# A change to a kernel

A Trainium2 kernel in Tile. Each change is traced through the code before it is run; then its result is given, and at the end why.

## The inputs

From the reference program:

~~~python
D_MODEL = 1024
BATCH = 1
SEQ = 512
DEPTH = 2
MEM_LEN = 256
EPS = 1e-6
NEG_INF = -1e30
FORCE_SCORE = 1e4
CONV_CH = 512
CONV_WIDTH = 31
NSA_HEADS = 8
NSA_KV_GROUPS = 2
NSA_HEAD_DIM = 64
CMP_BLOCK = 32
CMP_STRIDE = 16
CMP_HIDDEN = 256
SLC_BLOCK = 64
N_SELECT = 16
WINDOW = 512
NSA_QBLOCK = 64
MLA_HEADS = 4
Q_RANK = 384
KV_RANK = 256
QK_NOPE = 128
QK_ROPE = 64
V_DIM = 128
ROPE_THETA = 10000.0
ATTN_QBLOCK = 128
REL_BUCKETS = 32
REL_MAX_DIST = 128
XATTN_HEADS = 4
XATTN_HEAD_DIM = 128
FFN_HIDDEN = -(-8 * D_MODEL // (3 * 256)) * 256
IN_SIZES = (2 * CONV_CH, NSA_HEADS * NSA_HEAD_DIM, 6 * NSA_KV_GROUPS * NSA_HEAD_DIM, 3 * NSA_HEADS, Q_RANK, KV_RANK, QK_ROPE, 3 * D_MODEL)
IN_COLS = 2 * CONV_CH + NSA_HEADS * NSA_HEAD_DIM + 6 * NSA_KV_GROUPS * NSA_HEAD_DIM + 3 * NSA_HEADS + Q_RANK + KV_RANK + QK_ROPE + 3 * D_MODEL
kernel_name = 'hybrid_conformer_nsa_mla_block'
~~~

The reference program's inputs, by name, type and shape:

~~~text
x: float32 [1, 512, 1024]
mem: float32 [1, 256, 1024]
positions: int32 [1, 512]
rel_bias: float32 [32, 8]
norm_mix: float32 [2, 1024]
norm_xattn: float32 [2, 1024]
norm_mem: float32 [2, 1024]
norm_ffn: float32 [2, 1024]
norm_final: float32 [1024]
w_in: float32 [2, 1024, 6104]
conv_w: float32 [2, 31, 512]
conv_b: float32 [2, 512]
conv_ln_g: float32 [2, 512]
conv_ln_b: float32 [2, 512]
w_branch_conv: float32 [2, 512, 1024]
cmp_pos_k: float32 [2, 32, 64]
cmp_w1_k: float32 [2, 2048, 256]
cmp_b1_k: float32 [2, 256]
cmp_w2_k: float32 [2, 256, 64]
cmp_pos_v: float32 [2, 32, 64]
cmp_w1_v: float32 [2, 2048, 256]
cmp_b1_v: float32 [2, 256]
cmp_w2_v: float32 [2, 256, 64]
w_branch_nsa: float32 [2, 512, 1024]
mla_norm_q: float32 [2, 384]
mla_norm_kv: float32 [2, 256]
w_uq: float32 [2, 384, 768]
w_ukv: float32 [2, 256, 1024]
w_branch_mla: float32 [2, 512, 1024]
w_out: float32 [2, 1024, 1024]
w_xq: float32 [2, 1024, 512]
w_xkv: float32 [2, 1024, 1024]
w_xo: float32 [2, 512, 1024]
w_gate_up: float32 [2, 1024, 5632]
w_down: float32 [2, 2816, 1024]
~~~

## The kernel

This version passes the check below. Parts that the changes do not touch are left out, as marked.

~~~python
import math
from contextlib import ExitStack
import concourse.bass as bass
import concourse.tile as tile
from concourse import mybir
from concourse._compat import with_exitstack
F32 = mybir.dt.float32
F32R = mybir.dt.float32r
I32 = mybir.dt.int32
AF = mybir.ActivationFunctionType
OP = mybir.AluOpType
PSUM = bass.MemoryType.PSUM
DRAM = bass.MemoryType.DRAM
L = 2
T = 512
D = 1024
NT = T // 128
KD = D // 128
MEM = 256
EPS = 1e-6
NEG = -1e30
CH = 512
TAPS = 31
# ... lines 24 to 27 left out
Z_A, Z_B, Z_Q = 0, 512, 1024
Z_KC, Z_VC, Z_KS, Z_VS, Z_KW, Z_VW = 1536, 1664, 1792, 1920, 2048, 2176
Z_G, Z_CQ, Z_CKV, Z_KR = 2304, 2328, 2712, 2968
Z_M = 3032
def pieces(value, bits, n):
    out = []
    for _ in range(n - 1):
# ... lines 35 to 41 left out
def kernel_body(ctx, tc, x, mem, positions, rel_bias, norm_mix, norm_xattn, norm_mem, norm_ffn, norm_final,
# ... lines 43 to 46 left out
                      c_ident, c_flip, c_onehot, c_freq, out, dbg=None):
    nc = tc.nc
    cst = ctx.enter_context(tc.tile_pool(name="cst", bufs=1))
# ... lines 50 to 57 stand in the diff
    def bank(tag, name=None):
        return ps.tile([128, 512], F32, name=name or f"ps_{tag}", tag=tag, bufs=PBUFS[tag])
    def f(ap):
        return ap.bitcast(F32)
    def mm3(o, lh, ll, rh, rl, start, stop):
        nc.tensor.matmul(o, lh, rh, start=start, stop=False)
        nc.tensor.matmul(o, lh, rl, start=False, stop=False)
        nc.tensor.matmul(o, ll, rh, start=False, stop=stop)
    def hilo(hi, lo, src, scale=None):
        if scale is None:
            nc.scalar.copy(hi, src)
            nc.vector.tensor_tensor(lo, src, f(hi), op=OP.subtract)
        else:
            nc.scalar.activation(hi, src, AF.Copy, scale=scale)
            nc.vector.scalar_tensor_tensor(lo, src, scale, f(hi), op0=OP.mult, op1=OP.subtract)
    def load(parts):
        raw = new("raw", (128, 2048))
        for view, src in parts(raw):
            nc.sync.dma_start(view, src)
        return raw
    def unit(src, shape):
        n = math.prod(shape)
        h = new("wh", (128, 1024), F32R)
        l = new("wl", (128, 1024), F32R)
        names = " ".join("abc"[:len(shape)])
        kw = dict(zip("abc", shape))
        hv = h[:, :n].rearrange(f"p ({names}) -> p {names}", **kw) if len(shape) > 1 else h[:, :n]
        lv = l[:, :n].rearrange(f"p ({names}) -> p {names}", **kw) if len(shape) > 1 else l[:, :n]
        hilo(hv, lv, src)
# ... lines 87 to 93 stand in the diff
    def fm_blocks(w, cols, kt):
        per = 2048 // (kt * 128)
        for i in range(0, len(cols), per):
            c = cols[i:i + per]
            n = len(c)
            def parts(raw):
                rv = raw[:, :kt * n * 128].rearrange("p (k c) -> p k c", k=kt)
                j = 0
                while j < n:
                    e = j + 1
                    while e < n and c[e] == c[e - 1] + 128:
                        e += 1
                    yield (rv[:, :, j * 128:e * 128],
                           w[:, c[j]:c[j] + (e - j) * 128].rearrange("(k p) c -> p k c", p=128))
                    j = e
            raw = load(parts)
# ... lines 110 to 115 stand in the diff
            for k in range(kt):
                xh, xl = xs(k)
                mm3(o[:, c0:c1], wh[:, k, :], wl[:, k, :], xh[:, c0:c1], xl[:, c0:c1], k == 0, k == kt - 1)
    ident = cst.tile([128, 128], F32, name="ident")
# ... lines 120 to 122 left out
    mhalf = cst.tile([128, 8], F32, name="mhalf")
# ... lines 124 to 127 left out
    bd = dr.tile([2, 128, 4, 512], F32, name="bd")
# ... lines 129 to 139 left out
    def rstd_of(ss, n):
# ... lines 141 to 143 left out
        else:
            nc.vector.tensor_scalar(r[:, 0:1], ss[:, 0:1], EPS, None, op0=OP.add)
        nc.gpsimd.tensor_tensor(r[:, 1:2], r[:, 0:1], mhalf[:, 0:1], op=OP.pow)
        return r[:, 1:2]
    def norm_rows(halves, g):
# ... lines 149 to 155 stand in the diff
        for i, xh in enumerate(halves):
            nc.vector.scalar_tensor_tensor(hn[i], xh, r, g[:, i * 512:(i + 1) * 512], op0=OP.mult, op1=OP.mult)
        return hn
    def turn(src, n):
        tp = bank("t")
# ... lines 161 to 163 left out
    def norm_to_hT(halves, g, t):
        for i, h in enumerate(norm_rows(halves, g)):
            tp = turn(h, 4).rearrange("p (k c) -> p k c", k=4)
            hilo(hTh[:, 4 * i:4 * i + 4, t * 128:(t + 1) * 128], hTl[:, 4 * i:4 * i + 4, t * 128:(t + 1) * 128], tp)
    def show(name, ap, view=None):
        if dbg is not None and name in dbg:
            dst = dbg[name] if view is None else view(dbg[name])
            nc.gpsimd.dma_start(dst, ap)
# ... lines 172 to 174 left out
    def rotary_tables():
        pi = cst.tile([128, NT], I32, name="pos_i")
        nc.scalar.dma_start(pi, positions.rearrange("o (t p) -> p (o t)", p=128))
        fq = cst.tile([128, 32], F32, name="freq")
# ... lines 179 to 186 stand in the diff
        for e in (17, 6, 0):
            period = 2.0 * math.pi * 2.0 ** e
            nc.vector.tensor_scalar(k, a, 1.0 / period, magic, op0=OP.mult, op1=OP.add)
            nc.vector.tensor_scalar(k, k, magic, None, op0=OP.subtract)
# ... lines 191 to 207 left out
        for c0, c1 in ((0, 512), (512, NBIAS)):
# ... lines 209 to 223 left out
    seen = cst.tile([128, 1], F32, name="seen")
# ... lines 225 to 230 left out
        units = list(units) if tail is None else units
        held = []
# ... lines 233 to 263 left out
    def mix(l, x_src, g_mix, x_now):
        W = w_in[l]
# ... lines 266 to 268 left out
        for i, vec in enumerate((conv_b, conv_ln_g, conv_ln_b)):
            nc.scalar.dma_start(v1[i * 4:i * 4 + 4, 128:256], vec[l].rearrange("(m p) -> m p", p=128))
        for i, vec in enumerate((cmp_pos_k, cmp_pos_v)):
# ... lines 272 to 282 left out
        vT = new("vT", (128, 176))
        nc.vector.tensor_scalar(vT[:, 0:124], tv[:, 0:124], 0.5, None, op0=OP.mult)
        nc.vector.tensor_copy(vT[:, 124:173], tv[:, 124:173])
        cw = vT[:, 0:124].rearrange("p (m j) -> p m j", m=4)
        cb, lg, lb = vT[:, 124:128], vT[:, 128:132], vT[:, 132:136]
# ... lines 288 to 294 stand in the diff
            w = sum(c1 - c0 for c0, c1 in cols)
            for k0 in range(0, KD, 4):
                def parts(raw):
                    rv = raw[:, :4 * w].rearrange("p (k c) -> p k c", k=4)
# ... lines 299 to 303 left out
                rv = load(parts)[:, :4 * w].rearrange("p (k c) -> p k c", k=4)
                for k in range(0, 4, 2):
                    h, lo = unit(rv[:, k:k + 2, :], (2, w))
                    yield [(k0 + k + i, h[:, i, :], lo[:, i, :]) for i in range(2)]
# ... lines 308 to 314 stand in the diff
            nc.vector.tensor_tensor(d4[:, :, 0, :], s4[:, :, 1, :],
                                    nsinT[:, t, None, :].to_broadcast([128, n, 32]), op=OP.mult)
            nc.vector.tensor_tensor(d4[:, :, 1, :], s4[:, :, 0, :],
                                    sinT[:, t, None, :].to_broadcast([128, n, 32]), op=OP.mult)
# ... lines 319 to 331 left out
        tp = bank("t")
        for t in range(NT):
            nc.tensor.transpose(tp[0:64, t * 128:(t + 1) * 128], krot[:, t * 64:(t + 1) * 64], ident)
# ... lines 335 to 343 stand in the diff
            nc.gpsimd.memset(u[:, 0:TAPS - 1], 0.0)
            th = new("ca", name="th")
            nc.scalar.activation(th, p, AF.Tanh, scale=0.5)
            nc.vector.scalar_tensor_tensor(u[:, TAPS - 1:], th, 1.0, pa, op0=OP.add, op1=OP.mult)
            c = new("ca", name="ca")
            us[m] = c
            tc.cur_priority += 100000
            nc.vector.tensor_scalar(c, u[:, 0:T], cw[:, m, 0:1], cb[:, m:m + 1], op0=OP.mult, op1=OP.add)
# ... lines 352 to 359 stand in the diff
        sq = []
# ... lines 361 to 367 stand in the diff
            hilo(lat[i][0], lat[i][1], p, gl[:, i:i + 1])
            if i in (2, 4):
                if i == 2:
                    means = bank("mm")
# ... lines 372 to 376 left out
                sq = []
        cqT, ckvT = lat[:3], lat[3:]
        rst = new("rst", (128, 16))
        nc.vector.tensor_scalar(rst[:, 8:16], means[:, 0:8], EPS, None, op0=OP.add)
# ... lines 381 to 394 stand in the diff
                                 w_ukv[l].rearrange("(k p) c -> p k c", p=128))])
        rv = raw.rearrange("p (k h c) -> p k h c", k=2, h=4)
        wkh = new("wh", (128, 1024), F32R), new("wl", (128, 1024), F32R)
        wvh = new("wh", (128, 1024), F32R), new("wl", (128, 1024), F32R)
        for k in range(2):
            for w, c0 in ((wkh, 0), (wvh, 128)):
                hilo(w[0][:, k * 512:(k + 1) * 512].rearrange("p (h c) -> p h c", h=4),
                     w[1][:, k * 512:(k + 1) * 512].rearrange("p (h c) -> p h c", h=4), rv[:, k, :, c0:c0 + 128])
        for h in range(4):
            p = bank("mm")
            for k in range(2):
# ... lines 406 to 412 stand in the diff
            p = bank("mm")
            s = slice(t * 128, (t + 1) * 128)
# ... lines 415 to 420 left out
        raw = load(lambda raw: [(raw[:, k * 256:(k + 1) * 256].rearrange("p (h c) -> p h c", h=4),
# ... lines 422 to 424 left out
        for t in range(NT):
            p = bank("mm")
            s = slice(t * 128, (t + 1) * 128)
# ... lines 428 to 434 stand in the diff
        qpe = [None] * 4
        for m in range(2):
            tp = bank("mm")
# ... lines 438 to 443 left out
        for h0 in range(0, 4, 2):
            raw = load(lambda raw: [(raw[:, k * 256:(k + 1) * 256].rearrange("p (h c) -> p h c", h=2),
                                     wq[:, k, h0:h0 + 2, 0:128]) for k in range(3)])
            wn = unit(raw[:, 0:768].rearrange("p (k c) -> p k c", k=3), (3, 256))
            for h in range(h0, h0 + 2):
                p = bank("mm")
                c = slice((h - h0) * 128, (h - h0 + 1) * 128)
                for k in range(3):
# ... lines 452 to 465 stand in the diff
                S = bank("s")
                o = S[:, 0:n]
                nc.tensor.matmul(o, qn[h][0][:, q], kn[h][0][:, 0:n], start=True, stop=False)
                nc.tensor.matmul(o, qn[h][0][:, q], kn[h][1][:, 0:n], start=False, stop=False)
# ... lines 470 to 476 stand in the diff
                                               scalar=-NEG, op0=OP.add, op1=OP.min, accum_out=s[:, 0:1])
                nc.scalar.activation(p[:, 0:n], p[:, 0:n], AF.Exp, bias=s[:, 0:1], scale=-1.0, accum_out=s[:, 1:2])
# ... lines 479 to 484 stand in the diff
                for i in range(j, NT):
                    nc.tensor.transpose(tp[:, i * 128:(i + 1) * 128], P[i][:, j * 128:(j + 1) * 128], ident)
# ... lines 487 to 509 stand in the diff
                        o = slice(q * 64, q * 64 + 64)
                        base = p[r]
                        view = bass.AP(tensor=base.tensor, offset=base.offset + q,
                                       ap=[list(base.ap[0]), [2, 16], [16, NCMP]])
                        nc.vector.tensor_tensor(xv[o], view, pos2[i][o][:, :, None].to_broadcast([64, 16, NCMP]),
                                                op=OP.add)
                    hilo(xt[:, 0, :, g * NCMP:(g + 1) * NCMP], xt[:, 1, :, g * NCMP:(g + 1) * NCMP], xv)
                X.append(xt)
            elif i < 4:
                for g in range(2):
                    K2[i - 2][g] = (new("op", dt=F32R), new("op", dt=F32R))
                    stack_k(K2[i - 2][g][0], K2[i - 2][g][1], p, g == 1)
            else:
                for o in range(2):
                    h = 2 * (i - 4) + o
                    Q2[h] = new("op", dt=F32R)
                    stack_q(Q2[h], p, o == 1, 0.125)
        kc = new("kc", (128, 2, 2, 32), F32R)
        nc.vector.memset(f(kc), 0.0)
        vc = new("vc", (32, 2, 128), F32R)
        nc.vector.memset(f(vc), 0.0)
        def w2_parts(w, reps):
            def parts(raw):
                rv = raw[:, :reps * 128].rearrange("p (k r c) -> p k r c", k=2, r=reps)
                for r in range(reps):
# ... lines 535 to 573 stand in the diff
                o = bank("s")
                for k in range(2):
                    mm3(o[:, 0:n], w2k[0][:, k, :], w2k[1][:, k, :], hT[:, 0, k, 0:n], hT[:, 1, k, 0:n],
                        k == 0, k == 1)
                ov = o[:, 0:n].rearrange("p (g c) -> p g c", g=2)
                hilo(kc[:, 0, :, 0:NCMP], kc[:, 1, :, 0:NCMP], ov)
            else:
                raw2 = load(w2_parts(cmp_w2_v[l], 1))
                w2v = unit2(raw2[:, 0:128].rearrange("p (k c) -> p k c", k=2), (2, 64))
                o = bank("s")
                for g in range(2):
                    c = slice(g * NCMP, (g + 1) * NCMP)
                    for k in range(2):
                        mm3(o[0:NCMP, g * 64:(g + 1) * 64], hT[:, 0, k, c], hT[:, 1, k, c], w2v[0][:, k, :],
# ... lines 588 to 709 stand in the diff
                    continue
                nc.vector.scalar_tensor_tensor(gt, gt, 1.0, y, op0=OP.add, op1=OP.mult)
                nc.vector.tensor_tensor(acc[m], acc[m], gt, op=OP.add)
# ... lines 713 to 753 stand in the diff
            raw = load(lambda raw: [(raw.rearrange("p (k c) -> p k c", k=2),
                                     w[k0 * 128:(k0 + 2) * 128, :].rearrange("(k p) c -> p k c", p=128))])
# ... lines 756 to 758 left out
    def residual(acts, kt, w, xs, after, tail=2):
        tags = ("t", "t", "s", "s", "mm", "mm", "mm", "pv")
        accs = [bank(tag) for tag in tags]
        held = []
        def run(group, t):
            for c in range(2):
                for k, wh, wl in group:
                    xh, xl = acts(k)
# ... lines 767 to 784 left out
        xs = []
# ... lines 786 to 795 left out
    xs = load_x(xin)
    g_mix = load_gain(norm_mix[0])
    for l in range(L):
        fin = mix(l, x_src, g_mix, lambda t: xs[t])
        xs = load_x(x_src)
        gm = load_gain(norm_mem[l])
        mT = [(new("op", dt=F32R), new("op", dt=F32R)) for _ in range(4)]
# ... lines 803 to 809 stand in the diff
                tp = turn(h, 4).rearrange("p (k c) -> p k c", k=4)
                for k in range(2):
# ... lines 812 to 819 left out
        for h, wu in enumerate(fm_blocks(w_xkv[l], [128 * h for h in range(4)], KD)):
# ... lines 821 to 828 left out
        for k0 in range(0, KD, 4):
# ... lines 830 to 843 left out
        for wu in fm_blocks(w_xq[l], [128 * h for h in range(4)], KD):
# ... lines 845 to 851 left out
        for m in range(2):
            P = []
            for i in range(NT):
                q = slice(i * 128, (i + 1) * 128)
                S = bank("s")
                for o in range(2):
                    c = slice(o * 256, (o + 1) * 256)
                    mm3(S[:, c], qx[2 * m + o][0][:, q], qx[2 * m + o][1][:, q], kx[m][0][:, c], kx[m][1][:, c],
                        True, True)
                s = new("st", (128, 8), name="sx")
# ... lines 862 to 868 stand in the diff
                                         accum_out=s[:, 4 + o:5 + o])
                nc.vector.reciprocal(s[:, 6:8], s[:, 4:6])
# ... lines 871 to 874 left out
            for o in range(2):
                h = 2 * m + o
                pv = bank("pv")
                for t in range(2):
                    tp = bank("t")
# ... lines 880 to 890 left out
        last = l == L - 1
# ... lines 892 to 911 left out
        cols = []
# ... lines 913 to 915 left out
        for i, wu in enumerate(fm_blocks(w_gate_up[l], cols, KD)):
            m = 2 * (i // 4) + i % 2
# ... lines 918 to 924 stand in the diff
                a = pg[m]
                nc.vector.tensor_tensor(a, a, p, op=OP.mult)
# ... lines 927 to 965 left out
def kernel(**inputs):
# ... lines 967 to 974 left out
    for name, a in given.items():
        a = _np.ascontiguousarray(a)
        arrays[f"in_{name}_dram"] = a
        args.append(nc.dram_tensor(f"in_{name}_dram", a.shape, _mybir.dt.from_np(a.dtype), kind="ExternalInput").ap())
    for i, (shape, dtype) in enumerate(_OUTS):
        dt = _mybir.dt.from_np(_np.dtype(dtype))
        args.append(nc.dram_tensor(f"out_{i}_dram", shape, dt, kind="ExternalOutput").ap())
# ... lines 982 to 985 left out
~~~

## The check

Each version is built for the chip and then run in the instruction-level simulator with its race detector on. The run must end, and the outputs must be finite and agree with the reference within bounds. A version can fail by a data race, a semaphore race, a deadlock, NaN or inf, wrong values, a read of memory that it has not written, or a refusal by the build. The simulator fills memory that was never written with NaN and refuses most reads of bytes that still belong to an earlier tile. Tile gives a tile its slot at its first write; tiles of one tag take their slots in the order in which the code first writes them, while other ready work may be reordered; a deadlock over slots is found when the kernel is built. The race detector takes semaphore waits and drains, with what follows from them, as order. Queue order serves between TensorE's matmuls and transposes, except in the row-tile case below; on another engine it does not order a compute instruction's write after an earlier compute instruction's read, whatever the distance. It also counts as data races, when nothing orders them, two engines on one PSUM bank and 32-partition quadrant, reads included; two matmuls from different row tiles of one tiling mode into one bank and quadrant; and two Pool instructions in which different Q7 cores both read or both write the same 16 partitions, the cores being counted from each operand's start partition. A wait on an engine's compute instruction covers its earlier compute instructions. Most reads of SBUF or PSUM bytes last written under another tensor's name are refused, padding included.

## Change 1, to the kernel above

~~~diff
--- before.py
+++ after.py
@@ -50,8 +50,8 @@
     sb = ctx.enter_context(tc.tile_pool(name="sb", bufs=1))
     ps = ctx.enter_context(tc.tile_pool(name="ps", bufs=1, space=PSUM))
     dr = ctx.enter_context(tc.tile_pool(name="dr", bufs=1, space=DRAM))
-    BUFS = {"op": 36, "P": 6, "PTh": 2, "PTl": 2, "raw": 2, "wh": 3, "wl": 3, "o8": 1, "u": 2, "ca": 4, "BT": 1,
-            "st": 16, "st2": 8, "gB": 1, "vec": 1, "kc": 1, "vc": 1, "g24": 1, "rst": 1, "vT": 1, "gm": 2}
+    BUFS = {"op": 44, "PTh": 2, "PTl": 2, "raw": 2, "wh": 3, "wl": 3, "o8": 1, "u": 2, "ca": 4, "BT": 1,
+            "st": 16, "st2": 8, "gB": 1, "vec": 1, "kc": 1, "vc": 1, "g24": 1, "rst": 1, "vT": 1}
     PBUFS = {"mm": 3, "pv": 1, "s": 2, "t": 2}
     def new(tag, shape=(128, 512), dt=F32, name=None):
         return sb.tile(list(shape), dt, name=name or tag, tag=tag, bufs=BUFS[tag])
@@ -87,7 +87,7 @@
         return hv, lv
     def unit2(src, shape):
         n = math.prod(shape)
-        w = new("P", (128, 2, 256), F32R, name="w2")
+        w = new("op", (128, 2, 256), F32R, name="w2")
         v = [w[:, i, :n].rearrange("p (a b) -> p a b", a=shape[0]) for i in range(2)]
         hilo(v[0], v[1], src)
         return v
@@ -110,6 +110,30 @@
             rv = raw[:, :kt * n * 128].rearrange("p (k c) -> p k c", k=kt)
             for j in range(n):
                 yield unit(rv[:, :, j * 128:(j + 1) * 128], (kt, 128))
+    def ahead(units):
+        units = iter(units)
+        last = next(units)
+        for u in units:
+            yield last
+            last = u
+        yield last
+    def weave(main, filler):
+        due = 0.0
+        for want in main:
+            due += want
+            while due > 0.0:
+                got = next(filler, None)
+                if got is None:
+                    break
+                due -= got
+        for _ in filler:
+            pass
+    def fm_steps(o, wu, xs, kt):
+        wh, wl = wu
+        for k in range(kt):
+            xh, xl = xs(k)
+            mm3(o, wh[:, k, :], wl[:, k, :], xh, xl, k == 0, k == kt - 1)
+            yield 0.65
     def fm_gemm(o, wu, xs, kt, cols=((0, 512),)):
         wh, wl = wu
         for c0, c1 in cols:
@@ -149,7 +173,7 @@
         ss = new("st", (128, 8), name="ss")
         hn = []
         for i, xh in enumerate(halves):
-            h = new("P", name="hn")
+            h = new("op", name="hn")
             nc.scalar.activation(h, xh, AF.Square, scale=1.0 / 32.0, accum_out=ss[:, i:i + 1])
             hn.append(h)
         r = rstd_of(ss, 2)
@@ -179,8 +203,8 @@
         nc.scalar.dma_start(fq, c_freq)
         pf = cst.tile([128, NT], F32, name="pos_f")
         nc.vector.tensor_copy(pf, pi)
-        a = new("P", name="ang")[:, 0:128].rearrange("p (t d) -> p t d", t=NT)
-        k = new("P", name="turns")[:, 0:128].rearrange("p (t d) -> p t d", t=NT)
+        a = new("op", name="ang")[:, 0:128].rearrange("p (t d) -> p t d", t=NT)
+        k = new("op", name="turns")[:, 0:128].rearrange("p (t d) -> p t d", t=NT)
         for t in range(NT):
             nc.vector.tensor_scalar(a[:, t, :], fq, pf[:, t:t + 1], None, op0=OP.mult)
         magic = 1.5 * 2.0 ** 23
@@ -288,7 +312,7 @@
         pos2 = [vT[:, 136:152], vT[:, 152:168]]
         gl = vT[:, 168:173]
         g24 = new("g24", (128, NT, 24))
-        krot = new("P", name="krot")
+        krot = new("op", name="krot")
         V = [[new("op", dt=F32R) for g in range(2)] for b in range(2)]
         Vv = [[V[b][g].rearrange("p (j c) -> p j c", j=4) for g in range(2)] for b in range(2)]
         def x_units(n, cols):
@@ -308,7 +332,7 @@
         def rope(dst, src, n, t):
             s4 = src.rearrange("p h (q d) -> p h q d", q=2)
             d4 = dst.rearrange("p h (q d) -> p h q d", q=2)
-            tmp = new("P", name="rt")
+            tmp = new("op", name="rt")
             nc.vector.tensor_tensor(tmp[:, 0:n * 64].rearrange("p (h d) -> p h d", d=32),
                                     src.rearrange("p h (q d) -> p (h q) d", q=2),
                                     cosT[:, t, None, :].to_broadcast([128, 2 * n, 32]), op=OP.mult)
@@ -335,9 +359,9 @@
         stack_k(kpe[0], kpe[1], tp, False)
         us = [None] * 4
         def conv(m):
-            for i, wu in enumerate(fm_blocks(W, [Z_A + m * 128, Z_B + m * 128], KD)):
+            for i, wu in enumerate(ahead(fm_blocks(W, [Z_A + m * 128, Z_B + m * 128], KD))):
                 p = bank("mm")
-                fm_gemm(p, wu, hx, KD)
+                yield from fm_steps(p, wu, hx, KD)
                 if i == 0:
                     pa = p
             u = new("u", (128, T + TAPS - 1))
@@ -352,8 +376,9 @@
             for j in range(1, TAPS):
                 nc.vector.scalar_tensor_tensor(c, u[:, j:j + T], cw[:, m, j:j + 1], c, op0=OP.mult, op1=OP.add)
             tc.cur_priority -= 100000
-        conv(0)
-        conv(1)
+        for m in range(2):
+            for _ in conv(m):
+                pass
         if l == 0:
             bias_tables()
         lat = []
@@ -361,7 +386,7 @@
         for i, wu in enumerate(fm_blocks(W, [Z_CQ, Z_CQ + 128, Z_CQ + 256, Z_CKV, Z_CKV + 128], KD)):
             p = bank("mm")
             fm_gemm(p, wu, hx, KD)
-            q = new("P", name="sq")
+            q = new("op", name="sq")
             nc.scalar.activation(q, p, AF.Square, scale=(384 if i < 3 else 256) ** -0.5)
             sq.append(q)
             lat.append((new("op", dt=F32R), new("op", dt=F32R)))
@@ -381,14 +406,13 @@
         nc.gpsimd.tensor_tensor(rst[:, 0:8], rst[:, 8:16], mhalf, op=OP.pow)
         sc = (128 + 64) ** -0.5
         nc.vector.tensor_scalar(rst[:, 8:12], rst[:, 0:4], -sc, None, op0=OP.mult)
-        dg = new("P", name="dg")
+        dg = new("op", name="dg")
         for t in range(NT):
             nc.vector.tensor_scalar(dg[:, t * 128:(t + 1) * 128], ident, rst[:, 4 + t:5 + t], None, op0=OP.mult)
         p = bank("mm")
         nc.tensor.matmul(p, ones, dg, start=True, stop=True)
-        rk = new("gm", name="rk")
+        rk = new("op", name="rk")
         nc.scalar.copy(rk, p)
-        conv(2)
         kn = [None] * 4
         Vm = [None] * NT
         raw = load(lambda raw: [(raw.rearrange("p (k c) -> p k c", k=2),
@@ -406,7 +430,7 @@
                 c = slice(k * 512 + h * 128, k * 512 + (h + 1) * 128)
                 mm3(p, wkh[0][:, c], wkh[1][:, c], ckvT[k][0], ckvT[k][1], k == 0, k == 1)
             kn[h] = (new("op", dt=F32R), new("op", dt=F32R))
-            kf = new("P", name="kf")
+            kf = new("op", name="kf")
             nc.vector.tensor_tensor(kf, p, rk, op=OP.mult)
             hilo(kn[h][0], kn[h][1], kf)
         for t in range(NT):
@@ -428,7 +452,7 @@
             for k in range(3):
                 mm3(p[:, 0:256], cqT[k][0][:, s], cqT[k][1][:, s], wp[0][:, k, :], wp[1][:, k, :], k == 0, k == 2)
             if t % 2 == 0:
-                qr2 = new("P", name="qr")
+                qr2 = new("op", name="qr")
             qr = qr2[:, (t % 2) * 256:(t % 2 + 1) * 256]
             rope(qr.rearrange("p (h d) -> p h d", h=4), p[:, 0:256].rearrange("p (h d) -> p h d", h=4), 4, t)
             qrot.append(qr)
@@ -452,14 +476,12 @@
                     mm3(p, wn[0][:, k, c], wn[1][:, k, c], cqT[k][0], cqT[k][1], k == 0, k == 2)
                 qn[h] = (new("op", dt=F32R), new("op", dt=F32R))
                 hilo(qn[h][0], qn[h][1], p)
-        conv(3)
         o_mla = []
-        mask = new("gm", name="mask")
+        mask = new("op", name="mask")
         nc.gpsimd.memset(mask, 0.0)
         nc.gpsimd.affine_select(out=mask, in_=mask, pattern=[[-1, 512]], compare_op=OP.is_ge, fill=NEG, base=384,
                                 channel_multiplier=1)
-        for h in range(4):
-            P = []
+        def mla_soft(h, P):
             for i in range(NT):
                 n = (i + 1) * 128
                 q = slice(i * 128, (i + 1) * 128)
@@ -470,7 +492,7 @@
                 nc.tensor.matmul(o, qn[h][1][:, q], kn[h][0][:, 0:n], start=False, stop=False)
                 nc.tensor.matmul(o, qpe[h][:, q], kpe[0][:, 0:n], start=False, stop=False)
                 nc.tensor.matmul(o, qpe[h][:, q], kpe[1][:, 0:n], start=False, stop=True)
-                p = new("P")
+                p = new("op")
                 s = new("st", (128, 8), name="s1")
                 nc.vector.tensor_tensor_reduce(out=p[:, 0:n], in0=o, in1=mask[:, 512 - n:512],
                                                scale=rst[:, 8 + i:9 + i],
@@ -479,6 +501,8 @@
                 nc.vector.reciprocal(s[:, 2:3], s[:, 1:2])
                 nc.scalar.activation(p[:, 0:n], p[:, 0:n], AF.Copy, scale=s[:, 2:3])
                 P.append(p)
+                yield 1.0
+        def mla_out(h, P):
             pv = bank("pv")
             for j in range(NT):
                 tp = bank("t")
@@ -487,23 +511,33 @@
                 r = slice(j * 128, 512)
                 ph, pl = new("PTh", dt=F32R), new("PTl", dt=F32R)
                 hilo(ph[:, r], pl[:, r], tp[:, r])
+                yield 1.3
                 c = slice(h * 128, (h + 1) * 128)
                 mm3(pv[:, r], Vm[j][0][:, c], Vm[j][1][:, c], ph[:, r], pl[:, r], j == 0, j == NT - 1)
             o_mla.append((new("op", dt=F32R, name="om"), new("op", dt=F32R, name="om")))
             hilo(o_mla[h][0], o_mla[h][1], pv)
+        def mla():
+            P = [[] for _ in range(4)]
+            yield from mla_soft(0, P[0])
+            for h in range(4):
+                if h < 3:
+                    yield from mla_soft(h + 1, P[h + 1])
+                else:
+                    yield 2.0
+                yield from mla_out(h, P[h])
         X = []
         K2 = [[None, None], [None, None]]
         Q2 = [None] * HEADS
         cols = [Z_KC, Z_VC, Z_KS, Z_KW] + [Z_Q + 128 * i for i in range(4)]
-        blocks = fm_blocks(W, cols, KD)
+        blocks = ahead(fm_blocks(W, cols, KD))
         def nsa_block(i):
             wu = next(blocks)
             p = bank("mm")
-            fm_gemm(p, wu, hx, KD)
+            yield from fm_steps(p, wu, hx, KD)
             if i < 2:
                 xt = new(("o8", "BT")[i], (128, 2, 16, 64), F32R, name="xt")
                 for g in range(2):
-                    xf = new("u", (128, T + TAPS - 1), name="xf")
+                    xf = new("op", name="xf")
                     xv = xf[:, 0:496].rearrange("p (k c) -> p k c", k=16)
                     r = slice(g * 64, g * 64 + 64)
                     for q in range(2):
@@ -535,39 +569,46 @@
                     yield rv[:, :, r, :], w.rearrange("(k p) c -> p k c", p=128)
             return parts
         n = 2 * NCMP
+        hid = []
         def compress_in(i):
             w1 = (cmp_w1_k[l], cmp_w1_v[l])[i]
             xt = X[i]
+            def units():
+                for k0 in range(0, 16, 8):
+                    raw = load(lambda raw: [(raw.rearrange("p (k c) -> p k c", k=8),
+                                             w1[k0 * 128:(k0 + 8) * 128, :].rearrange("(k p) c -> p k c", p=128))])
+                    rv = raw.rearrange("p (k c) -> p k c", k=8)
+                    for k1 in range(0, 8, 4):
+                        yield k0 + k1, unit(rv[:, k1:k1 + 4, :], (4, 256))
             p = bank("mm")
-            for k0 in range(0, 16, 8):
-                raw = load(lambda raw: [(raw.rearrange("p (k c) -> p k c", k=8),
-                                         w1[k0 * 128:(k0 + 8) * 128, :].rearrange("(k p) c -> p k c", p=128))])
-                rv = raw.rearrange("p (k c) -> p k c", k=8)
-                for k1 in range(0, 8, 4):
-                    wh, wl = unit(rv[:, k1:k1 + 4, :], (4, 256))
-                    for k2 in range(4):
-                        k = k0 + k1 + k2
-                        mm3(p[0:n, 0:256], xt[:, 0, k, 0:n], xt[:, 1, k, 0:n], wh[:, k2, :], wl[:, k2, :],
-                            k == 0, k == 15)
-            return p
-        def compress_out(i, p):
-            b1 = new("P", name="b1")[0:64, 0:256]
+            for k1, (wh, wl) in ahead(units()):
+                for k2 in range(4):
+                    k = k1 + k2
+                    mm3(p[0:n, 0:256], xt[:, 0, k, 0:n], xt[:, 1, k, 0:n], wh[:, k2, :], wl[:, k2, :],
+                        k == 0, k == 15)
+                    yield 0.33
+            hid.append(p)
+        def compress_out(i):
+            p = hid[i]
+            b1 = new("op", name="b1")[0:64, 0:256]
             vec = (cmp_b1_k, cmp_b1_v)[i]
             nc.scalar.dma_start(b1, bass.AP(tensor=vec.tensor, offset=vec[l].offset, ap=[[0, 64], [1, 256]]))
-            h1 = new("P", name="h1")[0:64, 0:256]
-            u = new("P", name="gu")[0:64, 0:256]
+            h1 = new("op", name="h1")[0:64, 0:256]
+            u = new("op", name="gu")[0:64, 0:256]
             nc.vector.tensor_tensor(h1[0:n], p[0:n, 0:256], b1[0:n], op=OP.add)
             nc.vector.tensor_tensor(u[0:n], h1[0:n], h1[0:n], op=OP.mult)
             nc.vector.tensor_scalar(u[0:n], u[0:n], 0.044715, 1.0, op0=OP.mult, op1=OP.add)
             nc.vector.tensor_tensor(u[0:n], u[0:n], h1[0:n], op=OP.mult)
             nc.scalar.activation(u[0:n], u[0:n], AF.Tanh, scale=math.sqrt(2.0 / math.pi))
             nc.vector.scalar_tensor_tensor(h1[0:n], u[0:n], 1.0, h1[0:n], op0=OP.add, op1=OP.mult)
+            yield 4.0
             tp = bank("t")
             for k in range(2):
                 nc.tensor.transpose(tp[:, k * 64:k * 64 + n], h1[0:n, k * 128:(k + 1) * 128], ident[0:n, 0:n])
-            hT = new("P", (128, 2, 2, 64), F32R, name="h1T")
+            hT = new("op", (128, 2, 2, 64), F32R, name="h1T")
             tv = tp[:, 0:128].rearrange("p (k c) -> p k c", k=2)[:, :, 0:n]
             hilo(hT[:, 0, :, 0:n], hT[:, 1, :, 0:n], tv, 0.5)
+            yield 1.5
             if i == 0:
                 raw2 = load(w2_parts(cmp_w2_k[l], 2))
                 w2k = unit2(raw2[:, 0:256].rearrange("p (k c) -> p k c", k=2), (2, 128))
@@ -588,122 +629,171 @@
                             w2v[1][:, k, :], k == 0, k == 1)
                 ov = o[0:NCMP, 0:128].rearrange("p (g c) -> p g c", g=2)
                 hilo(vc[0:NCMP, :, 0:64], vc[0:NCMP, :, 64:128], ov)
-        nsa_block(0)
-        nsa_block(1)
-        c0 = compress_in(0)
-        c1 = compress_in(1)
-        for i in range(2, 8):
-            nsa_block(i)
-        compress_out(0, c0)
-        compress_out(1, c1)
+        def beside_mla():
+            yield from conv(2)
+            yield from nsa_block(0)
+            yield from nsa_block(1)
+            yield from conv(3)
+            yield from compress_in(0)
+            yield from compress_in(1)
+        weave(mla(), beside_mla())
+        def keys():
+            for i in range(2, 6):
+                yield from nsa_block(i)
+        def compress():
+            yield from compress_out(0)
+            yield from compress_out(1)
+        weave(compress(), keys())
         o_nsa = new("o8", (128, 4, T), name="o_nsa")
-        for g in range(2):
-            BT = new("BT", (128, 4, 512))
-            nc.sync.dma_start(BT, bd[g])
-            for i in range(NT):
-                n = (i + 1) * 128
-                q = slice(i * 128, (i + 1) * 128)
-                pv = bank("pv")
-                gates = g24[:, i, g * 12:(g + 1) * 12].rearrange("p (h b) -> p h b", b=3)
-                first = True
-                nb = 8 * (i + 1) - 1
+        BTs = [None, None]
+        pvs = {}
+        def bias_of(g):
+            BTs[g] = new("BT", (128, 4, 512))
+            nc.sync.dma_start(BTs[g], bd[g])
+        def gates_for(g, i):
+            return g24[:, i, g * 12:(g + 1) * 12].rearrange("p (h b) -> p h b", b=3)
+        def cmp_soft(g, i, P):
+            BT = BTs[g]
+            q = slice(i * 128, (i + 1) * 128)
+            gates = gates_for(g, i)
+            nb = 8 * (i + 1) - 1
+            S = bank("s")
+            Sv = S[:, 0:128].rearrange("p (h c) -> p h c", h=4)
+            for h in range(4):
+                for w in range(2):
+                    nc.tensor.matmul(Sv[:, h, :], Q2[4 * g + h][:, q], kc[:, w, g, :], start=w == 0, stop=w == 1)
+            A = new("op", name="Pc")
+            Av = A[:, 0:128].rearrange("p (h c) -> p h c", h=4)
+            if nb < 32:
+                nc.gpsimd.memset(A[:, 0:128], 0.0)
+            b0 = 415 - 128 * i
+            nc.vector.tensor_tensor(Av[:, :, 0:nb], Sv[:, :, 0:nb], BT[:, :, b0:b0 + 16 * nb - 15:16], op=OP.add)
+            m4 = new("st", (128, 8), name="m4")
+            nc.vector.tensor_reduce(m4[:, 0:4], Av[:, :, 0:nb], axis=mybir.AxisListType.X, op=OP.max)
+            nc.vector.tensor_tensor(Av[:, :, 0:nb], Av[:, :, 0:nb],
+                                    m4[:, 0:4, None].to_broadcast([128, 4, nb]), op=OP.subtract)
+            nc.scalar.activation(Av[:, :, 0:nb], Av[:, :, 0:nb], AF.Exp)
+            nc.vector.tensor_reduce(m4[:, 4:8], Av[:, :, 0:nb], axis=mybir.AxisListType.X, op=OP.add)
+            nc.vector.reciprocal(m4[:, 4:8], m4[:, 4:8])
+            nc.vector.tensor_tensor(m4[:, 4:8], m4[:, 4:8], gates[:, :, 0], op=OP.mult)
+            if i == 0:
+                nc.vector.tensor_scalar(m4[:, 4:8], m4[:, 4:8], seen, None, op0=OP.mult)
+            nc.vector.tensor_tensor(Av[:, :, 0:nb], Av[:, :, 0:nb],
+                                    m4[:, 4:8, None].to_broadcast([128, 4, nb]), op=OP.mult)
+            P.append(Av)
+            yield 0.7
+        def cmp_out(g, i, P):
+            pv = pvs[g, i] = bank("pv")
+            tp = bank("t")
+            for h in range(4):
+                nc.tensor.transpose(tp[0:32, h * 128:(h + 1) * 128], P[0][:, h, :], ident)
+            ph, pl = new("PTh", dt=F32R), new("PTl", dt=F32R)
+            hilo(ph[0:32], pl[0:32], tp[0:32])
+            yield 1.0
+            nc.tensor.matmul(pv, vc[:, g, :], ph[0:32], start=True, stop=False)
+            nc.tensor.matmul(pv, vc[:, g, :], pl[0:32], start=False, stop=False)
+        def big_soft(g, i, b, P):
+            BT = BTs[g]
+            n = (i + 1) * 128
+            q = slice(i * 128, (i + 1) * 128)
+            ka, kb = K2[b][g]
+            s8 = new("st", (128, 8), name="s8")
+            m8 = new("st", (128, 8), name="m8")
+            for h in range(4):
                 S = bank("s")
-                Sv = S[:, 0:128].rearrange("p (h c) -> p h c", h=4)
-                for h in range(4):
-                    for w in range(2):
-                        nc.tensor.matmul(Sv[:, h, :], Q2[4 * g + h][:, q], kc[:, w, g, :], start=w == 0, stop=w == 1)
-                A = new("P", name="Pc")
-                Av = A[:, 0:128].rearrange("p (h c) -> p h c", h=4)
-                if nb < 32:
-                    nc.gpsimd.memset(A[:, 0:128], 0.0)
-                b0 = 415 - 128 * i
-                nc.vector.tensor_tensor(Av[:, :, 0:nb], Sv[:, :, 0:nb], BT[:, :, b0:b0 + 16 * nb - 15:16], op=OP.add)
-                m4 = new("st", (128, 8), name="m4")
-                nc.vector.tensor_reduce(m4[:, 0:4], Av[:, :, 0:nb], axis=mybir.AxisListType.X, op=OP.max)
-                nc.vector.tensor_tensor(Av[:, :, 0:nb], Av[:, :, 0:nb],
-                                        m4[:, 0:4, None].to_broadcast([128, 4, nb]), op=OP.subtract)
-                nc.scalar.activation(Av[:, :, 0:nb], Av[:, :, 0:nb], AF.Exp)
-                nc.vector.tensor_reduce(m4[:, 4:8], Av[:, :, 0:nb], axis=mybir.AxisListType.X, op=OP.add)
-                nc.vector.reciprocal(m4[:, 4:8], m4[:, 4:8])
-                nc.vector.tensor_tensor(m4[:, 4:8], m4[:, 4:8], gates[:, :, 0], op=OP.mult)
-                if i == 0:
-                    nc.vector.tensor_scalar(m4[:, 4:8], m4[:, 4:8], seen, None, op0=OP.mult)
-                nc.vector.tensor_tensor(Av[:, :, 0:nb], Av[:, :, 0:nb],
-                                        m4[:, 4:8, None].to_broadcast([128, 4, nb]), op=OP.mult)
+                nc.tensor.matmul(S[:, 0:n], Q2[4 * g + h][:, q], ka[:, 0:n], start=True, stop=False)
+                nc.tensor.matmul(S[:, 0:n], Q2[4 * g + h][:, q], kb[:, 0:n], start=False, stop=True)
+                p = new("op")
+                nc.vector.tensor_tensor_reduce(out=p[:, 0:n], in0=S[:, 0:n], in1=BT[:, h, 512 - n:512],
+                                               scale=-1.0, scalar=-NEG, op0=OP.add, op1=OP.min,
+                                               accum_out=m8[:, h:h + 1])
+                nc.scalar.activation(p[:, 0:n], p[:, 0:n], AF.Exp, bias=m8[:, h:h + 1], scale=-1.0,
+                                     accum_out=s8[:, h:h + 1])
+                P.append(p)
+                yield 0.2 + 0.2 * i
+            nc.vector.reciprocal(s8[:, 4:8], s8[:, 0:4])
+            nc.vector.tensor_tensor(s8[:, 4:8], s8[:, 4:8], gates_for(g, i)[:, :, 1 + b], op=OP.mult)
+            for h in range(4):
+                nc.scalar.activation(P[h][:, 0:n], P[h][:, 0:n], AF.Copy, scale=s8[:, 4 + h:5 + h])
+        def big_out(g, i, b, P):
+            pv = pvs[g, i]
+            for j in range(i + 1):
                 tp = bank("t")
                 for h in range(4):
-                    nc.tensor.transpose(tp[0:32, h * 128:(h + 1) * 128], Av[:, h, :], ident)
+                    nc.tensor.transpose(tp[:, h * 128:(h + 1) * 128], P[h][:, j * 128:(j + 1) * 128], ident)
                 ph, pl = new("PTh", dt=F32R), new("PTl", dt=F32R)
-                hilo(ph[0:32], pl[0:32], tp[0:32])
-                nc.tensor.matmul(pv, vc[:, g, :], ph[0:32], start=True, stop=False)
-                nc.tensor.matmul(pv, vc[:, g, :], pl[0:32], start=False, stop=False)
-                for b in range(2):
-                    ka, kb = K2[b][g]
-                    s8 = new("st", (128, 8), name="s8")
-                    m8 = new("st", (128, 8), name="m8")
-                    P = []
-                    for h in range(4):
-                        S = bank("s")
-                        nc.tensor.matmul(S[:, 0:n], Q2[4 * g + h][:, q], ka[:, 0:n], start=True, stop=False)
-                        nc.tensor.matmul(S[:, 0:n], Q2[4 * g + h][:, q], kb[:, 0:n], start=False, stop=True)
-                        p = new("P")
-                        nc.vector.tensor_tensor_reduce(out=p[:, 0:n], in0=S[:, 0:n], in1=BT[:, h, 512 - n:512],
-                                                       scale=-1.0, scalar=-NEG, op0=OP.add, op1=OP.min,
-                                                       accum_out=m8[:, h:h + 1])
-                        nc.scalar.activation(p[:, 0:n], p[:, 0:n], AF.Exp, bias=m8[:, h:h + 1], scale=-1.0,
-                                             accum_out=s8[:, h:h + 1])
-                        P.append(p)
-                    nc.vector.reciprocal(s8[:, 4:8], s8[:, 0:4])
-                    nc.vector.tensor_tensor(s8[:, 4:8], s8[:, 4:8], gates[:, :, 1 + b], op=OP.mult)
-                    for h in range(4):
-                        nc.scalar.activation(P[h][:, 0:n], P[h][:, 0:n], AF.Copy, scale=s8[:, 4 + h:5 + h])
-                    for j in range(i + 1):
-                        tp = bank("t")
-                        for h in range(4):
-                            nc.tensor.transpose(tp[:, h * 128:(h + 1) * 128], P[h][:, j * 128:(j + 1) * 128], ident)
-                        ph, pl = new("PTh", dt=F32R), new("PTl", dt=F32R)
-                        hilo(ph, pl, tp)
-                        nc.tensor.matmul(pv, Vv[b][g][:, j, :], ph, start=False, stop=False)
-                        nc.tensor.matmul(pv, Vv[b][g][:, j, :], pl, start=False, stop=b == 1 and j == i)
-                half = new("P", name="oh")
+                hilo(ph, pl, tp)
+                yield 1.3
+                nc.tensor.matmul(pv, Vv[b][g][:, j, :], ph, start=False, stop=False)
+                nc.tensor.matmul(pv, Vv[b][g][:, j, :], pl, start=False, stop=b == 1 and j == i)
+            if b == 1:
+                q = slice(i * 128, (i + 1) * 128)
+                half = new("op", name="oh")
                 nc.scalar.copy(half[0:64], pv[64:128])
                 hv = half.rearrange("p (m o c) -> p m o c", m=2, o=2)
                 vv = pv.rearrange("p (m o c) -> p m o c", m=2, o=2)
                 for o in range(2):
                     nc.vector.tensor_tensor(o_nsa[o * 64:(o + 1) * 64, 2 * g:2 * g + 2, q], vv[0:64, :, o, :],
                                             hv[0:64, :, o, :], op=OP.add)
-        show(f"o_nsa{l}", o_nsa)
+        def nsa():
+            steps = [(g, i, b) for g in range(2) for i in range(NT) for b in (None, 0, 1)]
+            def soft(s, P):
+                g, i, b = s
+                if i == 0 and b is None:
+                    bias_of(g)
+                    if g == 1:
+                        for m in (6, 7):
+                            for _ in nsa_block(m):
+                                pass
+                return cmp_soft(g, i, P) if b is None else big_soft(g, i, b, P)
+            def outs(s, P):
+                g, i, b = s
+                return cmp_out(g, i, P) if b is None else big_out(g, i, b, P)
+            Ps = {s: [] for s in steps}
+            yield from soft(steps[0], Ps[steps[0]])
+            for a, b in zip(steps, steps[1:] + [None]):
+                if b is not None:
+                    yield from soft(b, Ps[b])
+                else:
+                    yield 4.0
+                yield from outs(a, Ps[a])
         def split4(src):
             r = []
             for k in range(4):
                 r.append((new("op", dt=F32R), new("op", dt=F32R)))
                 hilo(r[k][0], r[k][1], src[k])
             return r
-        def gates_of(b):
-            for wu in fm_blocks(W, [Z_M + b * D + 128 * m for m in range(KD)], KD):
-                p = bank("mm")
-                fm_gemm(p, wu, hx, KD)
-                yield p
-        def branch_of(w, act):
+        def branch_units(w):
             for c0 in range(0, D, 512):
                 raw = load(lambda raw: [(raw.rearrange("p (k c) -> p k c", k=4),
                                          w[:, c0:c0 + 512].rearrange("(k p) c -> p k c", p=128))])
                 rv = raw.rearrange("p (k c) -> p k c", k=4)
                 for c in range(0, 512, 256):
-                    wh, wl = unit(rv[:, :, c:c + 256], (4, 256))
-                    for e in range(0, 256, 128):
-                        p = bank("mm")
-                        for k in range(4):
-                            mm3(p, wh[:, k, e:e + 128], wl[:, k, e:e + 128], act[k][0], act[k][1], k == 0, k == 3)
-                        yield p
+                    yield unit(rv[:, :, c:c + 256], (4, 256))
         acc = []
         fin = []
         def merge(b, w, act):
-            br = branch_of(w, act)
-            for m, p in enumerate(gates_of(b)):
-                gt = new("gm")
+            gates = fm_blocks(W, [Z_M + b * D + 128 * m for m in range(KD)], KD)
+            branch = branch_units(w)
+            def units():
+                for m in range(KD):
+                    yield next(gates)
+                    if m % 2 == 0:
+                        yield next(branch)
+            st = ahead(units())
+            for m in range(KD):
+                wu = next(st)
+                p = bank("mm")
+                yield from fm_steps(p, wu, hx, KD)
+                gt = new("op")
                 nc.scalar.activation(gt, p, AF.Tanh, scale=0.5)
-                y = next(br)
+                if m % 2 == 0:
+                    wh, wl = next(st)
+                y = bank("mm")
+                e = m % 2 * 128
+                for k in range(4):
+                    mm3(y, wh[:, k, e:e + 128], wl[:, k, e:e + 128], act[k][0], act[k][1], k == 0, k == 3)
+                    yield 0.65
                 if b == 2:
                     acc.append(new("op", name="acc"))
                     nc.vector.scalar_tensor_tensor(acc[m], gt, 1.0, y, op0=OP.add, op1=OP.mult)
@@ -713,41 +803,48 @@
                 if b == 1:
                     fin.append((new("op", dt=F32R), new("op", dt=F32R)))
                     hilo(fin[m][0], fin[m][1], acc[m], 0.5)
-        merge(2, w_branch_mla[l], o_mla)
-        cn = []
-        for t in range(NT):
-            tp = bank("mm")
+        cS = []
+        def conv_norm():
+            cn = []
+            for t in range(NT):
+                tp = bank("mm")
+                for m in range(4):
+                    nc.tensor.transpose(tp[:, m * 128:(m + 1) * 128], us[m][:, t * 128:(t + 1) * 128], ident)
+                st = new("st2", (128, 8), name="bn")
+                mv = new("st2", (128, 8), name="mv")
+                nc.vector.bn_stats(st[:, 0:6], tp)
+                nc.vector.bn_aggr(mv[:, 0:2], st[:, 0:6])
+                nc.vector.tensor_scalar(mv[:, 2:3], mv[:, 1:2], EPS, None, op0=OP.add)
+                nc.gpsimd.tensor_tensor(mv[:, 3:4], mv[:, 2:3], mhalf[:, 0:1], op=OP.pow)
+                c = new("op", name="cn")
+                nc.vector.tensor_scalar(c, tp, mv[:, 0:1], mv[:, 3:4], op0=OP.subtract, op1=OP.mult)
+                cn.append(c)
+                yield 0.4
+            hb = new("st2", (128, 8), name="hb")
+            nc.vector.tensor_scalar(hb[:, 0:4], lg, 0.5, None, op0=OP.mult)
+            nc.vector.tensor_scalar(hb[:, 4:8], lb, 0.5, None, op0=OP.mult)
+            cT = []
             for m in range(4):
-                nc.tensor.transpose(tp[:, m * 128:(m + 1) * 128], us[m][:, t * 128:(t + 1) * 128], ident)
-            st = new("st2", (128, 8), name="bn")
-            mv = new("st2", (128, 8), name="mv")
-            nc.vector.bn_stats(st[:, 0:6], tp)
-            nc.vector.bn_aggr(mv[:, 0:2], st[:, 0:6])
-            nc.vector.tensor_scalar(mv[:, 2:3], mv[:, 1:2], EPS, None, op0=OP.add)
-            nc.gpsimd.tensor_tensor(mv[:, 3:4], mv[:, 2:3], mhalf[:, 0:1], op=OP.pow)
-            c = new("op", name="cn")
-            nc.vector.tensor_scalar(c, tp, mv[:, 0:1], mv[:, 3:4], op0=OP.subtract, op1=OP.mult)
-            cn.append(c)
-        hb = new("st2", (128, 8), name="hb")
-        nc.vector.tensor_scalar(hb[:, 0:4], lg, 0.5, None, op0=OP.mult)
-        nc.vector.tensor_scalar(hb[:, 4:8], lb, 0.5, None, op0=OP.mult)
-        cT = []
-        for m in range(4):
-            tp = bank("mm")
-            for t in range(NT):
-                nc.tensor.transpose(tp[:, t * 128:(t + 1) * 128], cn[t][:, m * 128:(m + 1) * 128], ident)
-            y = new("ca", name="cy")
-            th = new("u", (128, T + TAPS - 1), name="cth")
-            nc.vector.tensor_scalar(y, tp, lg[:, m:m + 1], lb[:, m:m + 1], op0=OP.mult, op1=OP.add)
-            nc.scalar.activation(th[:, 0:T], tp, AF.Tanh, bias=hb[:, 4 + m:5 + m], scale=hb[:, m:m + 1])
-            nc.vector.scalar_tensor_tensor(y, th[:, 0:T], 1.0, y, op0=OP.add, op1=OP.mult)
-            cT.append(y)
-        cS = []
-        for k in range(4):
-            cS.append((new("op", dt=F32R), new("op", dt=F32R)))
-            hilo(cS[k][0], cS[k][1], cT[k], 0.5)
-        merge(0, w_branch_conv[l], cS)
-        merge(1, w_branch_nsa[l], split4([o_nsa[:, k, :] for k in range(4)]))
+                tp = bank("mm")
+                for t in range(NT):
+                    nc.tensor.transpose(tp[:, t * 128:(t + 1) * 128], cn[t][:, m * 128:(m + 1) * 128], ident)
+                y = new("ca", name="cy")
+                th = new("u", (128, T + TAPS - 1), name="cth")
+                nc.vector.tensor_scalar(y, tp, lg[:, m:m + 1], lb[:, m:m + 1], op0=OP.mult, op1=OP.add)
+                nc.scalar.activation(th[:, 0:T], tp, AF.Tanh, bias=hb[:, 4 + m:5 + m], scale=hb[:, m:m + 1])
+                nc.vector.scalar_tensor_tensor(y, th[:, 0:T], 1.0, y, op0=OP.add, op1=OP.mult)
+                cT.append(y)
+                yield 0.4
+            for k in range(4):
+                cS.append((new("op", dt=F32R), new("op", dt=F32R)))
+                hilo(cS[k][0], cS[k][1], cT[k], 0.5)
+        def beside_nsa():
+            yield from merge(2, w_branch_mla[l], o_mla)
+            yield from conv_norm()
+            yield from merge(0, w_branch_conv[l], cS)
+        weave(nsa(), beside_nsa())
+        for _ in merge(1, w_branch_nsa[l], split4([o_nsa[:, k, :] for k in range(4)])):
+            pass
         return fin
     def row_units(w, kt):
         for k0 in range(0, kt, 2):
@@ -803,7 +900,7 @@
         for t in range(2):
             hs = []
             for c in range(2):
-                h = new("P", name="mr")
+                h = new("op", name="mr")
                 nc.sync.dma_start(h, mem[0, t * 128:(t + 1) * 128, c * 512:(c + 1) * 512])
                 hs.append(h)
             for i, h in enumerate(norm_rows(hs, gm)):
@@ -862,7 +959,7 @@
                 nc.vector.tensor_reduce(s[:, 0:2], S.rearrange("p (o c) -> p o c", o=2), axis=mybir.AxisListType.X,
                                         op=OP.max)
                 nc.vector.tensor_scalar(s[:, 2:4], s[:, 0:2], -sc, None, op0=OP.mult)
-                p = new("P")
+                p = new("op")
                 for o in range(2):
                     c = slice(o * 256, (o + 1) * 256)
                     nc.scalar.activation(p[:, c], S[:, c], AF.Exp, bias=s[:, 2 + o:3 + o], scale=sc,
@@ -918,7 +1015,7 @@
             p = bank("mm")
             fm_gemm(p, wu, hx, KD, ((0, 384), (384, 512)) if i == 0 else ((0, 512),))
             if i % 4 < 2:
-                s = new("P", name="sg")
+                s = new("op", name="sg")
                 nc.scalar.activation(s, p, AF.Silu)
                 pg[m] = s
             else:
~~~

### Trace

1. The hunks, in order.
- BUFS: "P" (6) and "gm" (2) go; "op" grows 36 to 44. "raw" 2, "wh" 3, "wl" 3 stay.
- `unit2`, `hn`, `ang`, `turns`, `krot`, `rt`, `sq`, `dg`, `rk`, `kf`, `qr`, `mask`, `Pc`, `oh`, `mr`, `sg`, the xattn `p`: tag becomes "op".
- `ahead`, `weave`, `fm_steps` are new: look-ahead over weight units, interleaving, yielding matmul steps on an "mm" bank.
- `conv` becomes a generator; conv(2) and conv(3) move beside MLA.
- MLA is split into `mla_soft` and `mla_out`, with the next head's softmax ahead.
- `blocks = ahead(fm_blocks(...))`; `xf` moves from "u" to "op".
- `compress_in` and `compress_out` yield; the banks of `compress_in` go to `hid`.
- `weave(mla(), beside_mla())`, `weave(compress(), keys())`.
- NSA is split into soft and out parts; blocks 6 and 7 are built at group 1. `show` of o_nsa is dropped.
- `merge` pulls gates and branch units through one `ahead`; `conv_norm` and two merges are woven with NSA.

2. Space. One [128,512] fp32 slot is 2 KiB per partition. Old: 36 + 6 + 2 = 44 slots; new: 44. The sum is unchanged. The largest shapes newly tagged "op", (128,2,256) and [128,512], are 2 KiB as well, so no slot grows.

3. Does "op" run out in MLA? Taking the left-out `kpe`, `Vm` and `qpe` lines as "op" tiles: V 4, kpe 2, kn 8, Vm 8, qn 8, qpe 4, mask 1 = 35. P of head 0 makes 39; after its softmax qn, kn and qpe of that head go, leaving 34. Head 1 adds 4 (38), and up to two `xf` make 40. The old 36 fits the same count at qn[2], because matmuls of head 3 can run into another mm bank and free cqT. This closes under 44.

4. "op" in NSA: V 4, K2 8, Q2 4 (blocks 4 and 5), o_mla 8 = 24. `big_soft` of b=1 while P of b=0 lives: 8, so 32. acc reaches 8 and one gt: 41. Once o_mla goes and cS (8) arrives, the sum is again 41. It fits.

5. PSUM. `pv` has one buffer: `pv = pvs[g, i] = bank("pv")` is called in `cmp_out`, and the outs of (g,i,1) come before the outs of (g,i+1,None), so one is live. "mm": hid[0] and hid[1] take two of three, leaving one for `nsa_block(2)`; `compress_out(0)` reads hid[0] without needing an mm bank. This resolves.

6. BT. X[1] uses "BT", last read in `compress_in(1)`, before `bias_of(0)`. `bias_of(1)` is emitted after `big_soft(0,3,1)`, the last reader of BTs[0]. o_nsa's first write comes long after X[0]'s last read. No cycle here.

7. Generator counts in `merge`. Units run g0,b0,g1,g2,b1,g3,g4,b2,g5,g6,b3,g7: twelve. `st` is asked once per m plus once for each even m: 8 + 4 = 12. `branch_units` gives 4. No StopIteration leaks. `cS` is read only after `conv_norm` fills it.

8. Now what `ahead` holds across calls. For `blocks`, `per = 2048 // (kt * 128)` = 2, so units (0,1), (2,3), (4,5), (6,7) each share one raw tile. First call: u0 and u1 are built, u0 returned. Second: u2 is built, u1 returned. Thus after `nsa_block(1)`, wh holds u2, and raw(2,3) stays live because u3's hilo has not been emitted.
Does conv(3) still fit? wh: u2 and two of conv's = 3 of 3. raw: raw(2,3) plus conv's one = 2 of 2. `compress_in` has one stream: u2, a0, a1, and its raws pass in turn through the other slot; a2 waits only for a0's matmuls. It fits exactly.

9. `keys()` runs `for i in range(2, 6)`. The call in nsa_block(5) builds u6 and returns u5. So on leaving, wh and wl hold u6, and raw(6,7) is live until u7's hilo. That hilo is emitted only in `nsa_block(6)`, inside `if g == 1` of `soft`, long after group 0 starts.

10. Does the first filler step of the NSA weave fit? `beside_nsa` starts `merge(2, ...)` after the first yield of `cmp_soft(0,0)`. `wu = next(st)` builds two units at once:
- g0: `fm_blocks` loads raw G(0,1), two gate blocks. It takes raw's second slot. g0's hilo runs; G stays live for g1.
- b0: `branch_units` calls `load(...)`: raw B, the third. "raw" has 2 slots.
Holders are raw(6,7), awaiting u7's hilo, and G, awaiting g1's hilo.

11. Can either release early, given that Tile may move ready work? g1's hilo writes a new "wh" tile. In wh order the tiles are u6, g0, b0, g1, ..., u7. Tiles of one tag are first written in code order, so g1's first write cannot precede b0's. b0's first write is `nc.scalar.copy(hi, src)` with src in raw B. Raw B has no slot. Likewise u7's wh tile comes later than b0's.
The cycle: raw B waits for G or raw(6,7); G waits for g1's hilo; g1 waits for b0's wh turn; b0 waits for raw B. raw(6,7) waits for u7, behind b0 too. Free wh slots do not help: u6 and g0 use two of three, yet order bars g1.

12. Did the earlier kernel face this? There all eight `nsa_block` calls ended before the first merge, so raw(6,7) was released; gates and branch raws were two of two. The new third holder makes the difference.

13. Remaining places. `merge` at m=1 asks wh for u6, b0, g1, g2: four against 3. g2 need only wait for g1's matmuls, which need nothing of g2, so that alone would not lock. Engine operands are unchanged in kind: gpsimd touches only SBUF, and evacuations stay on ScalarE and VectorE. In `conv` no yield stands between the two `cur_priority` changes.

14. Weighing. The values and races looked at give no fault. The raw-slot cycle does not depend on timing: it follows from two raw slots, a half-consumed raw(6,7), and merge's two streams. It should be met when the slots are assigned at build, before any simulation. The forecast is a deadlock on the "raw" tag.

Verdict before the run: it deadlocks (chance of passing: 4 in 100).

### Result

The version deadlocked.

~~~text
DeadlockException: Deadlock detected!
Tile kc_9328 (needed by I-9329, InstMemset from kernel.py::562) is waiting for a slot of tag 'kc' (without tag= or offset=, a tile's tag is its name) of pool 'sb' (bufs=1); all of that tag's slots are held by kc_1221.
Tile vc_9330 (needed by I-9331, InstMemset from kernel.py::564) is waiting for a slot of tag 'vc' (without tag= or offset=, a tile's tag is its name) of pool 'sb' (bufs=1); all of that tag's slots are held by vc_1223.
Tile gB_5001 (needed by I-5002, InstDMACopy from kernel.py::162) is waiting for a slot of tag 'gB' (without tag= or offset=, a tile's tag is its name) of pool 'sb' (bufs=1); all of that tag's slots are held by gB_4927.
Tile BT_3114 (needed by I-3115, InstDMACopy from kernel.py::652) is waiting for a slot of tag 'BT' (without tag= or offset=, a tile's tag is its name) of pool 'sb' (bufs=1); all of that tag's slots are held by BT_2252.
Tile raw_2281 (needed by I-2282, InstDMACopy from kernel.py::76) is waiting for a slot of tag 'raw' (without tag= or offset=, a tile's tag is its name) of pool 'sb' (bufs=2); all of that tag's slots are held by raw_2214, raw_2275.
Tile ps_s_2532 (needed by I-2533, InstMatmult from kernel.py::704) is waiting for a slot of tag 's' of pool 'ps' (bufs=2); all of that tag's slots are held by ps_s_2517, ps_s_2523.
If the tiles on a line above must be live at the same time, raise bufs= for their tag or give some of them another tag.
  line 1079, in kernel: with _tile.TileContext(nc) as tc:
~~~

## Trying a fix

Steps 9 to 11 found this fault: raw_2281 is the branch load, and raw_2214 and raw_2275 are the half-used raws of blocks 6, 7 and the gates. Blocks 6 and 7 must finish before merge starts; resuming them at group 1 would again meet two half-used raws.

~~~diff
--- before.py
+++ after.py
@@ -639,5 +639,5 @@
         weave(mla(), beside_mla())
         def keys():
-            for i in range(2, 6):
+            for i in range(2, 8):
                 yield from nsa_block(i)
         def compress():
@@ -742,8 +742,4 @@
                 if i == 0 and b is None:
                     bias_of(g)
-                    if g == 1:
-                        for m in (6, 7):
-                            for _ in nsa_block(m):
-                                pass
                 return cmp_soft(g, i, P) if b is None else big_soft(g, i, b, P)
             def outs(s, P):
~~~

With blocks 6 and 7 in `keys`, u7's hilo frees their raw before the NSA weave, so gates and branches have both slots. The new cost is four more Q2 tiles through group 0: about 28 long-lived, 8 of P, 4 of `acc` and one `gt` make 41 of 44 "op" slots. Group 0's Q2 tiles end before `acc` reaches 8. The remaining risk is an "op" tile in a left-out line, or a fault behind this one. Chance of passing: 85 in 100.

The patched version passed the check.

The build now finishes and the check passes; the patched version was not run on a chip. The patch cures the fault for the check. "Blocks 6 and 7 must finish before merge starts" is too strong: ending the look-ahead at block 5 and loading each branch unit by itself would, by count, also keep to two raws, untested. The build of blocks 6 and 7 beside NSA is given up, and four more "op" slots stay taken through group 0.

## Why change 1 failed

The deciding rule comes from the check's account of Tile: tiles of one tag are first written in code order, so a unit later in `wh` order cannot be built early to empty a raw tile. Before the change all eight blocks were used up before the first merge, which left both raw slots to the gates and the branch.

On a chip. The build stops while the instructions are being ordered, so no program exists and nothing reaches a chip.

On a chip. The build stops while the instructions are being ordered, so no program exists and nothing reaches a chip.

The trace in hindsight. Steps 9 to 11 decided it and hold: a raw left half used, three raws against two, and first-write order on `wh`. The message confirms the wait and the two holders, but does not say which streams they serve. Step 12 is right about the earlier kernel. Step 13's count of four `wh` tiles against 3 includes u6, which the patched version has used up before merge starts, so its pass does not test that count. Step 4's 41 was counted with four Q2 tiles; in the patched version all eight live through group 0, and the "op" tag still sufficed. Step 3 took `kpe`, `Vm` and `qpe` as "op" tiles from left-out lines; no "op" wait appears in the message. The run showed no second fault.

To carry over. When a look-ahead generator is paused across phases, count each source tile that it has only partly consumed as live, add the sources of every stream that runs before it resumes, and test whether first-write order on the destination tag lets any of them drain.
